# A change to a kernel

A Trainium2 kernel in Tile. Each change is traced through the code before it is run; then its result is given, and at the end why.

## The inputs

From the reference program:

~~~python
D_MODEL = 2048
BATCH = 1
SEQ = 512
DEPTH = 1
HEAD_DIM = 64
A_Q_HEADS = 12
A_KV_HEADS = 4
A_GROUP = A_Q_HEADS // A_KV_HEADS
WINDOW = 128
BLOCK = 128
B_HEADS = 12
C_HEADS = 4
C_HEAD_DIM = 128
MEM_TOKENS = 256
N_BRANCHES = 3
A_WIDTH = A_Q_HEADS * HEAD_DIM
A_KV_WIDTH = A_KV_HEADS * HEAD_DIM
B_WIDTH = B_HEADS * HEAD_DIM
C_WIDTH = C_HEADS * C_HEAD_DIM
EPS = 1e-6
NEG = -1e30
IN_SIZES = (A_WIDTH, A_KV_WIDTH, A_KV_WIDTH, A_WIDTH,
            B_WIDTH, B_WIDTH, B_WIDTH, B_WIDTH, B_HEADS,
            C_WIDTH, C_WIDTH,
            N_BRANCHES * D_MODEL)
IN_WIDTH = sum(IN_SIZES)
IN_OFFSETS = tuple(int(o) for o in np.cumsum(IN_SIZES)[:-1])
kernel_name = "hybrid_swa_fox_memory_gated_block"
_drawn_inputs = setup_inputs
def setup_inputs(seed: int = 0) -> dict:
    key = jax.random.key(seed)
    ks = jax.random.split(key, 20)
    f32 = jnp.float32
    nrm = lambda k, shape: jax.random.normal(k, shape, f32)
    return {
        "x": nrm(ks[0], (BATCH, SEQ, D_MODEL)),
        "mem": nrm(ks[1], (BATCH, MEM_TOKENS, D_MODEL)),
        "norm_gain": 1.0 + 0.02 * nrm(ks[2], (DEPTH, D_MODEL)),
        "mem_norm_gain": 1.0 + 0.02 * nrm(ks[3], (DEPTH, D_MODEL)),
        "w_in": nrm(ks[4], (DEPTH, D_MODEL, IN_WIDTH)) * D_MODEL ** -0.5,
        "b_forget": 3.0 + 0.5 * nrm(ks[5], (DEPTH, B_HEADS)),
        "q_gain_a": 1.0 + 0.02 * nrm(ks[6], (DEPTH, HEAD_DIM)),
        "k_gain_a": 1.0 + 0.02 * nrm(ks[7], (DEPTH, HEAD_DIM)),
        "sinks_a": 0.5 * nrm(ks[8], (DEPTH, A_Q_HEADS)),
        "q_gain_b": 1.0 + 0.02 * nrm(ks[9], (DEPTH, HEAD_DIM)),
        "k_gain_b": 1.0 + 0.02 * nrm(ks[10], (DEPTH, HEAD_DIM)),
        "q_gain_c": 1.0 + 0.02 * nrm(ks[11], (DEPTH, C_HEAD_DIM)),
        "k_gain_c": 1.0 + 0.02 * nrm(ks[12], (DEPTH, C_HEAD_DIM)),
        "w_mem_kv": nrm(ks[13], (DEPTH, D_MODEL, 2 * C_WIDTH)) * D_MODEL ** -0.5,
        "w_branch_a": nrm(ks[14], (DEPTH, A_WIDTH, D_MODEL)) * A_WIDTH ** -0.5,
        "w_branch_b": nrm(ks[15], (DEPTH, B_WIDTH, D_MODEL)) * B_WIDTH ** -0.5,
        "w_branch_c": nrm(ks[16], (DEPTH, C_WIDTH, D_MODEL)) * C_WIDTH ** -0.5,
        "w_out": nrm(ks[17], (DEPTH, D_MODEL, D_MODEL)) * D_MODEL ** -0.5,
    }
def setup_inputs(seed=0):
    import zlib
    import numpy as np
    out = dict(_drawn_inputs(seed))
    spreads = {}
    factors = {'norm_gain': 8.0,
     'mem_norm_gain': 8.0,
     'b_forget': 2.972,
     'q_gain_a': 8.0,
     'k_gain_a': 8.0,
     'sinks_a': 200.0,
     'q_gain_b': 8.0,
     'k_gain_b': 8.0,
     'q_gain_c': 8.0,
     'k_gain_c': 8.0}
    for name, (base, spread) in spreads.items():
        noise = np.random.default_rng([zlib.crc32(name.encode()), seed]).standard_normal(out[name].shape)
        drawn = base * np.exp(spread * noise) if base else spread * noise
        out[name] = __import__('jax').numpy.asarray(drawn.astype(out[name].dtype))
    for name, factor in factors.items():
        out[name] = (out[name] * factor).astype(out[name].dtype)
    return out
~~~

## The kernel

This version passes the check below. Parts that the changes do not touch are left out, as marked.

~~~python
import heapq
import itertools
from contextlib import ExitStack
import numpy as np
import concourse.bass as bass
import concourse.tile as tile
from concourse import mybir
from concourse._compat import with_exitstack
from concourse.masks import make_identity
F32 = mybir.dt.float32
F32R = mybir.dt.float32r
AF = mybir.ActivationFunctionType
# ... lines 13 to 15 left out
P = 128
D = 2048
S = 512
M = 256
KT = D // P
NT = S // P
EPS = 1e-6
# ... lines 23 to 26 left out
UK = 2
# ... lines 28 to 35 left out
def tile_hybrid_block(ctx, tc, xT, x, memT, mem, ng, mng, w_in, b_forget, gqa, gka, sinks, gqb, gkb, gqc, gkc,
                      w_mem, w_a, w_b, w_c, w_out, relm, out):
    nc = tc.nc
    ve, ac, po, pe, sy = nc.vector, nc.scalar, nc.gpsimd, nc.tensor, nc.sync
    cp = ctx.enter_context(tc.tile_pool(name="cp", bufs=1))
    yp = ctx.enter_context(tc.tile_pool(name="yp", bufs=1))
    wp = ctx.enter_context(tc.tile_pool(name="wp", bufs=2))
# ... lines 43 to 49 left out
    ah = [cp.tile([P, UK, S], F32R, name=f"ah{i}", tag=f"ah{i}") for i in range(KT // UK)]
    al = [cp.tile([P, UK, S], F32R, name=f"al{i}", tag=f"al{i}") for i in range(KT // UK)]
    def place(n, name, dtype=F32):
        return yp.tile([P, 2, S], dtype, tag=f"ys{n}", name=name)
    ys = {}
    def ysv(br, i):
        if (br, i // 2) not in ys:
            ys[br, i // 2] = place({"B": 0, "A": 3, "C": 6}[br] + i // 2, f"ys{br}{i // 2}")
        return ys[br, i // 2][:, i % 2, :]
    rstdb = cp.tile([P, S], F32, name="rstdb")
    relt = cp.tile([P, 256], F32, name="relt")
    ngt = cp.tile([P, KT], F32, name="ngt")
    mngt = cp.tile([P, KT], F32, name="mngt")
    ac.dma_start(out=ngt, in_=ng)
    gains = {}
    mhalf = cp.tile([P, 8], F32, name="mhalf")
# ... lines 66 to 86 stand in the diff
    rstd, rstd2, mrstd = rstds[:, 0:NT], rstds[:, NT:2 * NT], rstds[:, 2 * NT:2 * NT + 2]
    cq = cp.tile([P, NT, 12], F32, name="cq")
    cdram = nc.dram_tensor("c_rows", (12, S), F32, kind="Internal").ap()
    ysd = {n: nc.dram_tensor(f"ys_{n}", (k * P, S), F32, kind="Internal").ap() for n, k in (("A", 6), ("B", 6), ("C", 4))}
    gdr = [nc.dram_tensor(f"gates_{i}", (S, D), F32, kind="Internal").ap() for i in range(3)]
    yad = nc.dram_tensor("y_alpha", (D // 2, 1024), F32, kind="Internal").ap()
    xad = nc.dram_tensor("x_alpha", (D // 2, 1024), F32, kind="Internal").ap()
    xbd = nc.dram_tensor("x_beta", (D // 2, 768), F32, kind="Internal").ap()
    cnt = [0]
    agenda, seq = [], itertools.count()
    clock = [0.0]
    def at_slot(t, f):
        heapq.heappush(agenda, (t, next(seq), f))
    def later(dt, f):
        at_slot(clock[0] + dt, f)
    def tick():
        clock[0] += 0.5
        while agenda and agenda[0][0] <= clock[0]:
# ... lines 105 to 116 left out
    class Chain:
        def __init__(self, base, steps):
            self.base = base
            self.steps = list(steps)
            chains.append(self)
        def advance(self):
            while self.steps and self.base + self.steps[0][0] <= clock[0]:
                o, takes, f = self.steps[0]
                if any(free[n] < takes.count(n) for n in takes):
                    self.base = clock[0] + 0.5 - o
# ... lines 127 to 129 left out
                self.steps.pop(0)
                f()
            if not self.steps:
                chains.remove(self)
                chain_end[0] = clock[0]
    def w_tile(which, dtype=F32R):
        return wp.tile([P, 2, 512], dtype, tag=f"w{which}", name=f"w{which}{cnt[0]}")
    def weights(r0, segs, rows):
# ... lines 138 to 140 left out
        for w, c0, cn in segs:
            if rows:
                src = w[r0:r0 + 2 * P, c0:c0 + cn].rearrange("(k p) n -> p k n", p=P)
            else:
                src = w[r0:r0 + P, c0:c0 + 2 * cn].rearrange("p (k n) -> p k n", n=cn)
            sy.dma_start(out=raw[:, :, n:n + cn], in_=src)
            n += cn
        return raw, n
    def w_split(raw, n):
        h, l = w_tile("b"), w_tile("c")
        res = []
        for i in range(2):
            hi, lo = h[:, i, :], l[:, i, :]
            ac.copy(hi[:, :n], raw[:, i, :n])
# ... lines 155 to 164 left out
    class Stream:
# ... lines 166 to 170 left out
        def add(self, name, segs, kind, act, nkt, evac, pre=None):
            banks = {}
            nu = nkt if kind == "mem" else nkt // UK
            for u in range(nu):
                self.units.append((name, segs, kind, act, evac, pre, u, nu, banks))
        def fetch(self, i):
            while self.fetched <= min(i, len(self.units) - 1):
                name, segs, kind, act, evac, pre, u, nu, banks = self.units[self.fetched]
                self.raw[self.fetched] = weights(u * P if kind == "mem" else u * UK * P, segs, kind != "mem")
                self.fetched += 1
        def load(self, i):
            while self.next_load <= min(i, len(self.units) - 1):
                j = self.next_load
                name, segs, kind, act, evac, pre, u, nu, banks = self.units[j]
                if pre is not None and kind != "mem":
                    pre(u)
                if j == 0:
                    self.loaded[j] = first_unit(segs)
                    self.fetched = 1
                else:
                    self.fetch(j)
                    self.loaded[j] = w_split(*self.raw.pop(j))
                    if kind == "mem":
                        pre(u)
                self.next_load += 1
        def run(self, i):
            self.load(i + 1)
            if i >= 8:
                self.fetch(i + 2)
            name, segs, kind, act, evac, pre, u, nu, banks = self.units[i]
            ws = self.loaded.pop(i)
            xh, xl = act(u)
            last = u == nu - 1
            if kind == "mem":
                work = [(2 * c + t, c, 0, t) for c in range(2) for t in range(2)]
            elif last:
                work = [(b, k, k, b) for b in range(4) for k in range(UK)]
            else:
                work = [(b, k, k, b) for k in range(UK) for b in range(4)]
            todo = {}
            for b, w, k, t in work:
                todo[b] = todo.get(b, 0) + 3
                if u == 0 and b not in banks:
                    banks[b] = bank(2 + b // 2, f"{name}_{b}")
            fresh = set(banks) if u == 0 else set()
            seqs = []
            for b, w, k, t in work:
                hi, lo, n = ws[w]
                c = slice(t * P, (t + 1) * P)
                if kind == "chan":
                    pb = banks[b]
                    ops = [(hi[:, c], xh[:, k, :]), (hi[:, c], xl[:, k, :]), (lo[:, c], xh[:, k, :])]
                else:
                    pb = banks[b][:, :n]
                    ops = [(xh[:, k, c], hi[:, :n]), (xh[:, k, c], lo[:, :n]), (xl[:, k, c], hi[:, :n])]
                seqs.append([(b, pb, a, m) for a, m in ops])
            if i == 0:
                seqs = [[q[o] for q in seqs[4 * k:4 * k + 4]] for k in range(UK) for o in range(3)]
            done = 0
            for ops in seqs:
                for b, pb, a, m in ops:
                    todo[b] -= 1
                    pe.matmul(pb, a, m, start=b in fresh, stop=last and not todo[b])
                    fresh.discard(b)
                    done += 1
                    if last and not todo[b]:
                        evac(b, banks[b])
                    if done % 3 == 0:
                        tick()
    st = Stream()
    def act_x(u):
        return ah[u], al[u]
    tok = tc.tile_pool(name="tok", bufs=1)
# ... lines 244 to 250 stand in the diff
        return lambda: ve.scalar_tensor_tensor(out=al[u][:, k, :], in0=t[:, k, :], scalar=g, in1=f32(ah[u][:, k, :]),
                                               op0=ALU.mult, op1=ALU.subtract)
    def first_unit(segs):
        (w, c0, n), = segs
        raw, h, l = w_tile("a", F32), w_tile("b"), w_tile("c")
        t = earlyp.tile([P, UK, S], F32, tag="xraw", bufs=3, name="xraw0")
        res = []
        for k in range(UK):
            sy.dma_start(out=t[:, k, :], in_=xT[k * P:(k + 1) * P, :])
            sy.dma_start(out=raw[:, k, :n], in_=w[k * P:(k + 1) * P, c0:c0 + n])
        for k in range(UK):
            hi, lo = h[:, k, :], l[:, k, :]
            low = x_part(0, t, k)
            ve.tensor_copy(hi[:, :n], raw[:, k, :n])
# ... lines 265 to 271 stand in the diff
            return
        t = earlyp.tile([P, UK, S], F32, tag="xraw", bufs=3, name=f"xraw{u}")
# ... lines 274 to 295 stand in the diff
        rb = sbank("rstd_rows")
        for t in range(NT):
            pe.matmul(rb[:, t * P:(t + 1) * P], bb[:, t, :], ident, start=(t == 0), stop=(t == NT - 1))
        ve.tensor_copy(rstdb, rb)
    def power(out_ap, v, n):
# ... lines 301 to 318 stand in the diff
        n = nh * hd
        r = cp.tile([P, 3, 8], F32, tag="nr", bufs=4, name=f"nr_{name}")
        ss, v, rs = (r[:, i, :nh] for i in range(3))
        tv = t.rearrange("p (h d) -> p h d", d=hd)
        def square():
            j = tokp.tile([P, 512], F32, tag="sc", bufs=2, name=f"sq_{name}")
            ac.activation(j[:, :n], t, AF.Square)
            later(1, lambda: mean(j))
        def mean(j):
            ve.tensor_reduce(ss, j[:, :n].rearrange("p (h d) -> p h d", d=hd), axis=AX.X, op=ALU.add)
            ve.tensor_scalar(v, ss, 1.0 / hd if bare is None else rstd2[:, bare:bare + 1], EPS, op0=ALU.mult, op1=ALU.add)
            power(rs, v, nh)
        def scale():
            if bare is not None:
                ve.tensor_scalar(rs, rs, rstd[:, bare:bare + 1], None, op0=ALU.mult)
            ve.tensor_tensor(tv, tv, rs.unsqueeze(2).to_broadcast([P, nh, hd]), op=ALU.mult)
        later(wait, square)
        later(wait + 3, scale)
    toks = {}
    klt, kcnt = [], [0]
    def evac_qk(key, tag, n, hd, bufs, scale=rstd, nt=NT, after=None, wait=0.5):
        nh = n // hd
        state = {}
        def f(b, pb, c0=0):
            if after is not None:
                after(b, pb)
            if b == 0:
                state["t"] = tokp.tile([P, nt, n], F32, tag=tag, bufs=bufs, name=f"t_{key}")
            t = state["t"]
            if scale is None:
                ac.copy(t[:, b, :], pb[:, c0:c0 + n])
            else:
                ac.activation(t[:, b, :], pb[:, c0:c0 + n], AF.Copy, scale=scale[:, b:b + 1])
            normalise(t[:, b, :], nh, hd, f"{key}{b}", wait, b if scale is None else None)
            if b == nt - 1:
                toks[key] = t
        return f
    def evac_v(key, nh):
        state = {}
        def f(b, pb, c0=0):
            if b == 0:
                state["v"] = tokp.tile([P, NT, nh, P], F32R, tag="V", bufs=1, name=f"V_{key}")
            v = state["v"]
            n = nh * 64
            src = pb[:, c0:c0 + n].rearrange("p (h d) -> p h d", d=64)
            ac.activation(v[:, b, :, 0:64], src, AF.Copy, scale=rstd[:, b:b + 1])
            ve.scalar_tensor_tensor(out=v[:, b, :, 64:128], in0=src, scalar=rstd[:, b:b + 1],
                                    in1=f32(v[:, b, :, 0:64]), op0=ALU.mult, op1=ALU.subtract)
            if b == NT - 1:
                toks[key] = v
        return f
    fl = cp.tile([P, NT, 12], F32, name="fl")
    def evac_f(b, pb):
        ve.scalar_tensor_tensor(out=fl[:, b, :], in0=pb[:, 384:396], scalar=rstd[:, b:b + 1], in1=bfor,
                                op0=ALU.mult, op1=ALU.add)
        if b == NT - 1:
            later(5, forget)
    def forget():
        def T(n):
            return earlyp.tile([P, NT * 12], F32, name=f"f_{n}")
        xv = fl.rearrange("p t h -> p (t h)")
        a, e, d, r, s, z, q, lf = (T(n) for n in "aedrszql")
        ops = [lambda: ve.scalar_tensor_tensor(out=a, in0=xv, scalar=-1.0, in1=xv, op0=ALU.mult, op1=ALU.max),
               lambda: ac.activation(e, a, AF.Exp, scale=-1.0),
# ... lines 383 to 387 left out
               lambda: ve.tensor_scalar(q, z, 1.0 / 15, None, op0=ALU.mult)]
        for c in (13, 11, 9, 7, 5, 3):
            ops.append(lambda c=c: ve.scalar_tensor_tensor(out=q, in0=q, scalar=1.0 / c, in1=z, op0=ALU.add, op1=ALU.mult))
        ops += [lambda: ve.scalar_tensor_tensor(out=q, in0=q, scalar=1.0, in1=s, op0=ALU.add, op1=ALU.mult),
                lambda: ve.tensor_scalar(d, xv, 0.0, None, op0=ALU.min),
                lambda: ve.scalar_tensor_tensor(out=lf, in0=q, scalar=-2.0, in1=d, op0=ALU.mult, op1=ALU.add)]
        for n, f in enumerate(ops):
# ... lines 395 to 397 left out
    def forget_rows(lfv):
# ... lines 399 to 401 left out
        for t in range(NT):
            pe.transpose(tp[:12, t * P:(t + 1) * P], lfv[:, t, :], ident)
        rows = earlyp.tile([12, S], F32, name="f_rows")
        ve.tensor_copy(rows, tp[:12, :])
        zero = earlyp.tile([12, S], F32, name="f_zero")
        po.memset(zero, 0.0)
        cr = earlyp.tile([12, S], F32, name="f_cum")
        ve.tensor_tensor_scan(cr, rows, zero, 0.0, op0=ALU.add, op1=ALU.add)
        sy.dma_start(out=cdram, in_=cr)
        later(5, lambda: forget_cols(cr))
    def forget_cols(cr):
        free["T"] -= 1
        later(1, lambda: release("T"))
        tq = tbank("f_tq")
        for t in range(NT):
            pe.transpose(tq[:, t * 12:(t + 1) * 12], cr[:, t * P:(t + 1) * P], ident[:12, :12])
        ve.tensor_copy(cq.rearrange("p t h -> p (t h)"), tq[:, :48])
    class Attn:
        pass
    at = Attn()
    def tbank(name):
        return bank(0, name)
    def sbank(name):
        return bank(1, name)
# ... lines 426 to 432 left out
    def q_stack(tb, half, g, name, n=S):
        q = at.p.tile([P, S], F32R, tag="Q", bufs=3, name=name)
        r = slice(half * 64, half * 64 + 64)
        ac.activation(q[0:64, :], tb[r, :], AF.Copy, scale=g[r, :])
        later(1, lambda: ve.scalar_tensor_tensor(out=q[64:128, :], in0=tb[r, :], scalar=g[r, :], in1=f32(q[0:64, :]),
                                                 op0=ALU.mult, op1=ALU.subtract))
        return q
    def k_stack(tb, half, g, name):
        kh = at.p.tile([P, S], F32R, tag="KH", bufs=3, name=name)
# ... lines 442 to 444 left out
        ac.activation(kh[0:64, :], tb[r, :], AF.Copy, scale=g[r, :])
        later(1, lambda: ve.scalar_tensor_tensor(out=kl[0:64, :], in0=tb[r, :], scalar=g[r, :], in1=f32(kh[0:64, :]),
                                                 op0=ALU.mult, op1=ALU.subtract))
        ac.activation(kh[64:128, :], tb[r, :], AF.Copy, scale=g[r, :])
        return kh, kl
    def split(dst_hi, dst_lo, src):
        ac.copy(dst_hi, src)
        def low():
            ve.tensor_tensor(dst_lo, src, f32(dst_hi), op=ALU.subtract)
            release("T")
        later(0.5, low)
    def pv_out(av, dst, half, name):
        def copy():
            tmp = tokp.tile([P, 512], F32, tag="sc", bufs=2, name=name)
            ac.copy(tmp[0:64, :], av[64:128, :])
# ... lines 460 to 468 left out
    def scaled(p, den, i):
        ve.reciprocal(den[:, 4 + i:5 + i], den[:, i:i + 1])
        po.tensor_scalar(p, p, den[:, 4 + i:5 + i], None, op0=ALU.mult)
    def head_B(h, kv):
        s = {}
        def s1(i):
# ... lines 475 to 482 left out
            sb = sbank(f"sB{h}_{i}")
# ... lines 484 to 486 left out
            ve.tensor_tensor_reduce(out=pi, in0=sb[:, :n], in1=bi[:, :n], scale=-1.0, scalar=3.0e38,
                                    op0=ALU.add, op1=ALU.min, accum_out=nm)
            release("bias")
            later(0.5, lambda: ac.activation(pi, pi, AF.Exp, bias=nm, scale=-1.0, accum_out=den[:, i:i + 1]))
# ... lines 491 to 493 left out
            bi = at.p.tile([P, S], F32, tag="bias", bufs=2, name=f"biB{h}_{i}")
# ... lines 495 to 524 left out
        steps = [(o[2], ["bias"], lambda: sb(0)), (o[3], ["bias"], lambda: sb(1)), (o[4], ["P"], lambda: s1(0)),
                 (o[5], [], lambda: s1(1)), (o[6], ["bias"], lambda: sb(2)), (o[7], ["bias"], lambda: sb(3)),
# ... lines 527 to 531 left out
    def head_A(h, kv):
        s = {}
        def s1(pr):
            q, kh, kl, v, hv = kv()
            if pr == 0:
                bi = s["bi"] = at.p.tile([P, S], F32, tag="bias", bufs=2, name=f"biA{h}")
                po.tensor_scalar(bi[:, :256], relt, -float(slopes[h]), None, op0=ALU.mult)
                p = at.p.tile([P, 1280], F32, tag="P", bufs=2, name=f"pA{h}")
                s["den"] = cp.tile([P, 16], F32, tag="den", bufs=2, name=f"denA{h}")
                s["p"] = p[:, :1028].rearrange("p (i k) -> p i k", k=257)
                ve.tensor_copy(s["p"][:, :, 256:257], nsink[:, h:h + 1].unsqueeze(1).to_broadcast([P, NT, 1]))
            bi, den, pv = s["bi"], s["den"], s["p"]
            sb = sbank(f"sA{h}_{pr}").rearrange("p (i k) -> p i k", k=256)
# ... lines 545 to 547 left out
            for i in (2 * pr, 2 * pr + 1):
                c = P if i == 0 else 0
                nm = den[:, 8 + i:9 + i]
                ve.tensor_tensor_reduce(out=pv[:, i, c:256], in0=sb[:, i % 2, c:], in1=bi[:, c:256], scale=-1.0,
                                        scalar=nsink[:, h:h + 1], op0=ALU.add, op1=ALU.min, accum_out=nm)
                later(0.5, lambda i=i, c=c, nm=nm: ac.activation(
                    pv[:, i, c:257], pv[:, i, c:257], AF.Exp, bias=nm, scale=-1.0, accum_out=den[:, i:i + 1]))
                later(2, lambda i=i, c=c: scaled(pv[:, i, c:256], den, i))
        def s2(g):
# ... lines 557 to 562 left out
            for j in (2 * g, 2 * g + 1):
                pe.transpose(tb[:, c:c + P], pv[:, j, 128:256], ident)
                c += P
                if j < NT - 1:
# ... lines 567 to 570 left out
        def s3():
            q, kh, kl, v, hv = kv()
            av = avbank(f"avA{h}")
            for j in (0, 2, 1, 3):
                n = 256 if j < 3 else 128
                for w, t in enumerate((s["hi"], s["lo"])):
# ... lines 577 to 584 left out
    def head_C(h, kv):
        s = {}
        def s1(pr):
            qh, ql, kh, kl, vh, vl = kv()
            if pr == 0:
                p = at.p.tile([P, 1280], F32, tag="P", bufs=2, name=f"pC{h}")
# ... lines 591 to 593 left out
            sb = sbank(f"sC{h}_{pr}").rearrange("p (i k) -> p i k", k=M)
# ... lines 595 to 602 left out
            for i in (2 * pr, 2 * pr + 1):
                later(0.5, lambda i=i: ac.activation(pv[:, i, :], sb[:, i % 2, :], AF.Exp, bias=nm[:, i % 2:i % 2 + 1],
                                                     scale=1.0, accum_out=den[:, i:i + 1]))
                later(2, lambda i=i: scaled(pv[:, i, :], den, i))
        def s2(j):
# ... lines 608 to 612 left out
            for i in range(NT):
                pe.transpose(tb[:, i * P:(i + 1) * P], pv[:, i, j * P:(j + 1) * P], ident)
            split(s["hi"][:, j * S:(j + 1) * S], s["lo"][:, j * S:(j + 1) * S], tb)
        def s3():
# ... lines 617 to 620 left out
            for j in range(2):
                ph, pl = s["hi"][:, j * S:(j + 1) * S], s["lo"][:, j * S:(j + 1) * S]
# ... lines 623 to 626 left out
            later(1, lambda: ac.copy(y, av))
# ... lines 628 to 633 left out
    def plan(bases, heads):
        t0 = clock[0]
        for base, steps in zip(bases, heads, strict=True):
            Chain(t0 + base, steps)
    def heads_B(part):
        cache = {}
        def prep(pr, which):
            if which == "q":
                cb = at.p.tile([P, 2, S], F32, tag="cb", bufs=2, name=f"cb{part}{pr}")
                for e in range(2):
                    h = part * 6 + 2 * pr + e
                    sy.dma_start(out=cb[:, e, :], in_=cdram[h:h + 1, :].partition_broadcast(P))
                cache[pr, "c"] = cb
            src = toks[f"{which}B{part}"]
            tb = heads_T(src, pr * P, NT, f"t{which}B{part}{pr}")
            f, g = (q_stack, "qb") if which == "q" else (k_stack, "kb")
            cache[pr, which] = [f(tb, e, gains[g], f"{which}B{part}{pr}{e}") for e in range(2)]
            later(1, lambda: release("T"))
        def mk(hl):
            def kv():
                q, k = cache[hl // 2, "q"][hl % 2], cache[hl // 2, "k"][hl % 2]
                return q, k[0], k[1], toks[f"vB{part}"], hl, cache[hl // 2, "c"][:, hl % 2, :]
            pre = [(STEPS_B[0], ["T", "Q", "Q", "cb"], lambda: prep(hl // 2, "q")),
                   (STEPS_B[1], ["T", "KH", "KH", "KL", "KL"], lambda: prep(hl // 2, "k"))] if hl % 2 == 0 else []
            return pre + head_B(part * 6 + hl, kv)
        return [mk(hl) for hl in range(6)]
    def heads_A():
        qc_, kc_ = {}, {}
        def prep_q(h):
            part, pr = h // 6, (h % 6) // 2
            tq = heads_T(toks[f"qA{part}"], pr * P, NT, f"tqA{h}")
            qc_[h // 2] = [q_stack(tq, e, gains["qa"], f"qA{h}{e}") for e in range(2)]
            later(1, lambda: release("T"))
        def prep_k(g):
            tk = heads_T(toks["kA"], (g // 2) * P, NT, f"tkA{g}")
            kc_[g] = k_stack(tk, g % 2, gains["ka"], f"kA{g}")
# ... lines 670 to 678 left out
    def heads_C():
        cache = {}
        def prep_q(h):
            tq = heads_T(toks[f"qC{h // 2}"], (h % 2) * P, NT, f"tqC{h}")
            qh = at.p.tile([P, S], F32R, tag="Q", bufs=3, name=f"qhC{h}")
            ql = at.p.tile([P, S], F32R, tag="Q", bufs=3, name=f"qlC{h}")
            ac.activation(qh, tq, AF.Copy, scale=gains["qc"])
            later(1, lambda: ve.scalar_tensor_tensor(out=ql, in0=tq, scalar=gains["qc"], in1=f32(qh),
                                                     op0=ALU.mult, op1=ALU.subtract))
            cache["q", h] = (qh, ql)
            later(1, lambda: release("T"))
        def prep_k(h):
            tk = heads_T(toks["mk"], h * P, 2, f"tkC{h}")
            kh = at.p.tile([P, S], F32R, tag="KH", bufs=3, name=f"khC{h}")
            kl = at.p.tile([P, S], F32R, tag="KH", bufs=3, name=f"klC{h}")
            ac.activation(kh[:, :M], tk[:, :M], AF.Copy, scale=gains["kc"])
            later(1, lambda: ve.scalar_tensor_tensor(out=kl[:, :M], in0=tk[:, :M], scalar=gains["kc"],
                                                     in1=f32(kh[:, :M]), op0=ALU.mult, op1=ALU.subtract))
            cache["k", h] = (kh[:, :M], kl[:, :M])
            later(1, lambda: release("T"))
        def mk(h):
            def kv():
                return cache["q", h] + cache["k", h] + toks["mv"]
            return [(STEPS_C[0], ["T", "Q", "Q"], lambda: prep_q(h)), (STEPS_C[1], ["T", "KH", "KH"], lambda: prep_k(h))] + head_C(h, kv)
        return [mk(h) for h in range(4)]
    def two(f, g, split_at):
        def e(b, pb):
            f(b, pb, 0)
            g(b, pb, split_at)
        return e
# ... lines 709 to 715 stand in the diff
        st.add(f"vB{part}", [(w_in, VB + c, 384)], "tok", act_x, KT, evac_v(f"vB{part}", 6))
    b_chunks(0)
    n_p1 = len(st.units)
    b_chunks(1)
    n_p2 = len(st.units)
    for part in range(2):
        st.add(f"qA{part}", [(w_in, QA + part * 384, 384)], "tok", act_x, KT, evac_qk(f"qA{part}", "tq", 384, 64, 2))
    st.add("kvA", [(w_in, KA, 512)], "tok", act_x, KT, two(evac_qk("kA", "tk", 256, 64, 1), evac_v("vA", 4), 256))
    n_p3 = len(st.units)
    mact = {}
    def load_m(k0):
        if k0 == 0:
            mem_acts(0)
        if k0 % 2 == 1 and k0 + 1 < KT:
            mem_acts((k0 + 1) // 2)
    def mem_acts(u):
        t = tokp.tile([P, 512], F32, tag="sc", bufs=2, name=f"mraw{u}")
        tv = t.rearrange("p (k n) -> p k n", k=UK)
        sy.dma_start(out=tv, in_=memT[u * UK * P:(u + 1) * UK * P, :].rearrange("(k p) n -> p k n", p=P))
        hl = place(6 + u % 2, f"mhl{u}", F32R)
        h, l = (hl[:, i, :].rearrange("p (k n) -> p k n", k=UK) for i in range(2))
        mact[u] = (h, l)
        def part(k):
            g = mngt[:, u * UK + k:u * UK + k + 1]
            ac.activation(h[:, k, :], tv[:, k, :], AF.Copy, scale=g)
            later(0.5, lambda: ve.scalar_tensor_tensor(out=l[:, k, :], in0=tv[:, k, :], scalar=g, in1=f32(h[:, k, :]),
                                                       op0=ALU.mult, op1=ALU.subtract))
        for k in range(UK):
            if u == 0:
                part(k)
            else:
                later(1 + 0.5 * k, lambda k=k: part(k))
    ev_mk = evac_qk("mk", "tkC", 512, 128, 1, scale=mrstd, nt=2, wait=3)
    mvs = {}
    def evac_m(b, pb):
# ... lines 751 to 757 left out
        ac.activation(v[:, 0, t, :], pb, AF.Copy, scale=mrstd[:, t:t + 1])
        ve.scalar_tensor_tensor(out=v[:, 1, t, :], in0=pb, scalar=mrstd[:, t:t + 1], in1=f32(v[:, 0, t, :]),
                                op0=ALU.mult, op1=ALU.subtract)
        if t == 1:
            toks["mv"] = (v[:, 0], v[:, 1])
    ev_c = [evac_qk(f"qC{i}", "tq", 256, 128, 2) for i in range(2)]
    zorder = (("B", 0), ("B", 2), ("B", 4), ("A", 0), ("A", 2), ("A", 4), ("C", 0), ("C", 2))
    zcol = {"A": ZA, "B": ZB, "C": ZC}
    def evac_z(c):
        state, mul = {}, []
        def f(b, pb):
# ... lines 769 to 772 left out
            if e == 0:
                state[b] = (at.p.tile([P, 2, S], F32, tag="cb", bufs=2, name=f"z{br}{i}") if c < 2
                            else place(b // 2, f"z{br}{i}"))
            z = state[b - e]
            ve.tensor_tensor(z[:, e, :], pb, rstdb, op=ALU.mult)
            if e == 0:
                return
            later(1.5 + 1.5 * b if c == 3 else 0.5, lambda: ve.tensor_tensor(y, y, z, op=ALU.mult))
            def last():
                ve.tensor_tensor(y, y, z, op=ALU.mult)
                sy.dma_start(out=ysd[br][i * P:(i + 2) * P, :].rearrange("(k p) n -> p k n", p=P), in_=y)
            mul.append((z, last))
            if b == 3:
                tail = c == 3
                later(8 if tail else 1, lambda: [ac.activation(z, z, AF.Sigmoid) for z, _ in mul])
# ... lines 788 to 794 left out
    st.add("mem", [(w_mem, 0, 512)], "mem", lambda u: tuple(a[:, u % UK:u % UK + 1, :] for a in mact[u // UK]), KT,
# ... lines 796 to 812 left out
    def fetch_x(xs, u, dram):
        sy.dma_start(out=xs, in_=dram[u * 2 * P:(u + 1) * 2 * P, :].rearrange("(k p) n -> p k n", p=P))
    def blocks(xs):
        return xs.rearrange("p k (t n) -> p (k t) n", t=2)
    def parts(hi, lo, src, dt=0.5):
        ac.copy(hi, src)
        later(dt, lambda: ve.tensor_tensor(lo, src, f32(hi), op=ALU.subtract))
# ... lines 820 to 826 left out
        ve.tensor_tensor(out, a, b, op=ALU.add)
    def sub(out, a, b):
        ve.tensor_tensor(out, a, b, op=ALU.subtract)
    def plan_sums(t0):
        def one(u, n):
            xa, xb = (place(i, f"x{i}s{u}").rearrange("p k (t n) -> p (k t) n", t=2) for i in (n, n + 1))
            a, s1, s2, d = (xa[:, i, :] for i in range(4))
            s3, c, s4, b = (xb[:, i, :] for i in range(4))
            rows = [slice((2 * u + k) * P, (2 * u + k + 1) * P) for k in range(2)]
            halves = [slice(0, 256), slice(256, 512)]
            for dst, k, h in ((a, 0, 0), (b, 0, 1), (c, 1, 0), (d, 1, 1)):
                sy.dma_start(out=dst, in_=xT[rows[k], halves[h]])
            def norm(dst, k, h):
                ve.scalar_tensor_tensor(out=dst, in0=dst, scalar=ngt[:, 2 * u + k:2 * u + k + 1],
                                        in1=rstdb[:, halves[h]], op0=ALU.mult, op1=ALU.mult)
            def store():
                r = slice(u * P, (u + 1) * P)
                sy.dma_start(out=xad[r, :].rearrange("p (k n) -> p k n", n=256), in_=xa)
                sy.dma_start(out=xbd[r, :].rearrange("p (k n) -> p k n", n=256), in_=xb[:, 0:3, :])
            steps = [lambda: (norm(a, 0, 0), norm(b, 0, 1)), lambda: (norm(c, 1, 0), norm(d, 1, 1)),
                     lambda: (add(s1, b, d), sub(s2, s1, a)), lambda: (sub(s3, a, b), sub(s4, c, s2)), store]
            for i, f in enumerate(steps):
                later(5.5 + 1.5 * i, f)
        for u in range(NP):
            at_slot(t0 + (0, 9, 18, 27, 44, 72, 100, 128)[u], lambda u=u: one(u, 3 + 2 * (u % 2)))
    class Late:
        def __init__(self):
            self.units = []
            self.done = {"load": 0, "sums": 0, "early": 0, "split": 0}
# ... lines 856 to 859 left out
        def run(self, lo, hi):
            for i in range(lo, hi):
                self.step("load", i + 3)
                self.step("split", i + 1)
                later(0.5, lambda: self.step("sums", i + 2))
                later(2, lambda: self.step("early", i + 2))
                self.units[i].run()
# ... lines 867 to 879 left out
    class Product:
# ... lines 881 to 883 left out
        def load(self):
            w, c, k = self.dram, self.c, 2 * self.u * P
            if self.pre is not None:
                self.pre(self.u)
            self.raw = raw = raw_tile()
            if self.second:
                sy.dma_start(out=raw[:, 0:2, :], in_=w[k + P:k + 2 * P, c:c + 1024].rearrange("p (a n) -> p a n", a=2))
                sy.dma_start(out=raw[:, 2, :], in_=w[k:k + P, c + 512:c + 1024])
            else:
                sy.dma_start(out=raw[:, 0:2, :], in_=w[k:k + P, c:c + 1024].rearrange("p (a n) -> p a n", a=2))
                sy.dma_start(out=raw[:, 2:4, :], in_=w[k + P:k + 2 * P, c:c + 1024].rearrange("p (a n) -> p a n", a=2))
# ... lines 895 to 903 left out
        def half(self, n):
# ... lines 905 to 907 left out
            src = self.raw[:, some[0]:some[-1] + 1:max(some[-1] - some[0], 1), :]
# ... lines 909 to 917 left out
        def run(self):
            u = self.u
            xh, xl = ay[u] if self.second else ax[u]
            count = [0]
            for n, (m, xa, wa) in enumerate(SECOND if self.second else FIRST):
                hi, lo = self.w[wa]
                for t in range(2):
                    if u == 0:
                        self.banks[m, t] = bank(self.tags[n], f"{m}_{wcnt[0]}_{t}")
                    o = self.banks[m, t]
                    c = slice(t * P, (t + 1) * P)
                    for i, (x, w) in enumerate(((xh, hi), (xl, hi), (xh, lo))):
                        mm(count, o, x[:, xa, c], w, start=(u == 0 and i == 0), stop=(u == NP - 1 and i == 2))
                    if u == NP - 1:
                        self.done(m, t, o)
    class Blocks:
        def __init__(self, w, c, tags, finish, resid=None):
# ... lines 935 to 1002 left out
    def plan_x(left):
# ... lines 1004 to 1007 left out
        def beta(u):
# ... lines 1009 to 1011 left out
            sy.dma_start(out=xs, in_=xbd[u * P:(u + 1) * P, :].rearrange("p (k n) -> p k n", n=256))
            later(5, lambda: parts(*y_tiles(u, "x"), xs, 1))
        t0 = left - 32
        for u in range(NP):
            later(max(0, t0 - 16 + 2.5 * u), lambda u=u: beta(u))
            later(t0 - 0.5 + 4 * u, lambda u=u: alpha(u))
        for dt, what, i in ((11, "load", 0), (15, "load", 1), (19, "load", 2), (21, "sums", 0), (23, "sums", 1), (25, "sums", 2),
                            (28, "early", 0)):
            later(t0 + dt, lambda what=what, i=i: late.step(what, i))
        later(left - 2.5, lambda: late.step("split", 0))
        later(left - 0.5, lambda: late.step("early", 1))
    def gates(gi, cpair):
        c = cpair * 1024
        def finish(h, t, r):
            def fin():
                ac.activation(r, r, AF.Sigmoid)
                ac.dma_start(out=gdr[gi][tiles_of(t)[h], c:c + 1024].rearrange("p (a n) -> p a n", a=2), in_=r)
            later(4, fin)
        turn = 3 * (len(late.units) // (2 * NP))
        tags = [(turn + n) % 4 for n in range(4)]
        b = Blocks(w_in, GATE + gi * D + c, (tags, tags), finish)
# ... lines 1033 to 1041 left out
    def plan_ys():
        def one(br, p, q):
            xs = place(3 + q % 2, f"y{br}{p}")
            fetch_x(xs, p, ysd[br])
            def two():
                h = cp.tile([P, UK, S], F32R, tag=f"ah{q}", name=f"ysh{q}")
                l = cp.tile([P, UK, S], F32R, tag=f"al{q}", name=f"ysl{q}")
# ... lines 1049 to 1055 left out
    class Branch:
        def __init__(self, cg, bi, p, banks, g):
            self.cg, self.bi, self.p, self.banks, self.g = cg, bi, p, banks, g
        def load(self):
            br, w, npair, gi, base = BR[self.bi]
            self.raw = raw_tile()
            sy.dma_start(out=self.raw[:, 0:2, :],
                         in_=w[self.p * 2 * P:(self.p + 1) * 2 * P, self.cg * 512:(self.cg + 1) * 512]
                         .rearrange("(k p) n -> p k n", p=P))
# ... lines 1065 to 1068 left out
        def split(self):
# ... lines 1070 to 1072 left out
            if self.p == 0:
                for i in range(2):
                    t = r_tile(f"g{br}")
                    sy.dma_start(out=t, in_=gdr[gi][i * 2 * P:(i + 1) * 2 * P, self.cg * 512:(self.cg + 1) * 512]
                                 .rearrange("(b p) n -> p b n", p=P))
                    self.g[2 * i], self.g[2 * i + 1] = t[:, 0, :], t[:, 1, :]
        def run(self):
            br, w, npair, gi, base = BR[self.bi]
            xh, xl = y_split[base + self.p]
            first, last = self.p == 0, self.p == npair - 1
            if first:
                self.banks["tags"] = tags = ((2, 3), (0, 1))[ucnt[0] % 2]
                for b in range(4):
                    self.banks[b] = bank(tags[b // 2], f"u{br}{self.cg}_{b}")
                ucnt[0] += 1
            count = [0]
            for b in range(4):
                c = slice(b * P, (b + 1) * P)
                for k in range(2):
                    for i, (x, wt) in enumerate(((xh, self.hi), (xl, self.hi), (xh, self.lo))):
                        mm(count, self.banks[b], x[:, k, c], wt[:, k, :], start=(first and k == 0 and i == 0),
                           stop=(last and k == 1 and i == 2))
                if last:
                    self.evac(b)
            if self.cg == 3 and last and self.bi == 0:
                plan_y()
        def evac(self, b):
            o, g = self.banks[b], self.g[b]
            if self.bi == 0:
# ... lines 1102 to 1104 left out
                ve.tensor_tensor(y_acc[b], o, g, op=ALU.mult)
                return
            y = y_acc[b]
            ve.tensor_tensor(g, o, g, op=ALU.mult)
            if self.bi == 1:
                po.tensor_tensor(y, y, g, op=ALU.add)
# ... lines 1111 to 1114 left out
    def plan_y():
        def one(u):
            xs = blocks(place(3 + u % 2, f"ya{u}"))
            sy.dma_start(out=xs, in_=yad[u * P:(u + 1) * P, :].rearrange("p (k n) -> p k n", n=256))
# ... lines 1119 to 1121 left out
    def flip(cg, y, tags):
# ... lines 1123 to 1131 left out
        def out(u, banks):
# ... lines 1133 to 1135 left out
            for dst, j, h in ((b, 0, 1), (d, 1, 1), (a, 0, 0), (c, 1, 0)):
                ac.copy(dst, banks[j][:, h * 256:(h + 1) * 256])
            def sums():
# ... lines 1139 to 1142 left out
                if cg < 3:
                    sy.dma_start(out=yad[u * P:(u + 1) * P, :].rearrange("p (k n) -> p k n", n=256), in_=xa)
# ... lines 1145 to 1150 left out
    for cg in range(4):
        for bi, (br, w, npair, gi, base) in enumerate(BR):
# ... lines 1153 to 1156 left out
    def outputs(cpair, tags):
        c = cpair * 1024
        cols = slice(c, c + 1024)
        def finish(h, t, r):
            (ac if h else sy).dma_start(out=out[tiles_of(t)[h], cols].rearrange("p (a n) -> p a n", a=2), in_=r)
        return Blocks(w_out, c, tags, finish, resid=x)
# ... lines 1163 to 1167 left out
            for t in range(2):
                later(7 + 2 * t, lambda t=t: left.add_resid(0, t))
    left.plan(1, left.second_1)
    left.plan(0, left.first_2, left_resid)
    right.plan(0, right.first_1)
    right.plan(1, right.second_2, lambda u: right.load_resid() if u == 0 else None)
    def run(lo, hi):
        for k in range(lo, hi):
            st.run(k)
    manual = tc.manual_schedule(engines={mybir.EngineType.PE, mybir.EngineType.DVE, mybir.EngineType.Activation, mybir.EngineType.Pool})
    manual.__enter__()
    wz = earlyp.tile([P, S], F32R, name="wz")
    ve.memset(rstdb, 0.0)
    ve.tensor_copy(wz, rstdb)
    wb = tbank("warm_up")
# ... lines 1183 to 1195 stand in the diff
    for e in range(2):
        kt = at.p.tile([P, S], F32R, name=f"kl{e}", tag=f"kl{e}")
        po.memset(f32(kt[64:128, :]), 0.0)
        klt.append(kt)
    plan(BASES_B[0], heads_B(0))
    run(n_p1, n_p2)
    plan(BASES_B[1], heads_B(1))
    run(n_p2, n_p3)
    plan(BASES_A, heads_A())
    run(n_p3, n_p4)
    plan(BASES_C, heads_C())
    k = n_p4
    while k < n_p5 - 8 and (chains or k < n_p4 + 10 or clock[0] < chain_end[0] + 1.5):
        run(k, k + 1)
        k += 1
# ... lines 1211 to 1213 left out
    with tc.tile_pool(name="gp", bufs=1) as pool:
        gp.append(pool)
        plan_x(4 * (n_p5 - k))
        run(k, n_p5)
        late.run(0, n_gates - 8)
        plan_ys()
        late.run(n_gates - 8, len(late.units))
        flush()
        manual.__exit__(None, None, None)
_NAMES = ["xT", "x", "memT", "mem", "ng", "mng", "w_in", "b_forget", "gqa", "gka", "sinks", "gqb", "gkb", "gqc", "gkc",
          "w_mem", "w_a", "w_b", "w_c", "w_out", "relm"]
def kernel(**inputs):
    import concourse.bacc as bacc
    from concourse.bass_utils import run_bass_kernel_spmd
    def layer(n):
        return np.asarray(inputs[n])[0]
    xi, mi = layer("x"), layer("mem")
    rel = np.arange(P)[:, None] + P - np.arange(2 * P)[None, :]
    relm = np.where((rel >= 0) & (rel < P), rel, 1e33).astype(np.float32)
    vals = {
        "xT": xi.T, "x": xi, "memT": mi.T, "mem": mi,
        "ng": layer("norm_gain").reshape(KT, P).T, "mng": layer("mem_norm_gain").reshape(KT, P).T,
        "w_in": layer("w_in"), "b_forget": layer("b_forget").reshape(1, 12), "sinks": layer("sinks_a").reshape(1, 12),
        "gqa": layer("q_gain_a").reshape(64, 1), "gka": layer("k_gain_a").reshape(64, 1),
        "gqb": layer("q_gain_b").reshape(64, 1), "gkb": layer("k_gain_b").reshape(64, 1),
        "gqc": layer("q_gain_c").reshape(128, 1), "gkc": layer("k_gain_c").reshape(128, 1),
        "w_mem": layer("w_mem_kv"), "w_a": layer("w_branch_a"), "w_b": layer("w_branch_b"), "w_c": layer("w_branch_c"),
        "w_out": layer("w_out"), "relm": relm,
# ... lines 1242 to 1244 left out
    for n in _NAMES:
        a = np.ascontiguousarray(vals[n])
        arrays[f"in_{n}_dram"] = a
        args[n] = nc.dram_tensor(f"in_{n}_dram", a.shape, mybir.dt.from_np(a.dtype), kind="ExternalInput").ap()
    out = nc.dram_tensor("out_0_dram", (S, D), F32, kind="ExternalOutput").ap()
# ... lines 1250 to 1252 left out
    return r.results[0]["out_0_dram"].reshape(1, S, D)
~~~

## The check

Each version is built for the chip and then run in the instruction-level simulator with its race detector on. The run must end, and the outputs must be finite and agree with the reference within bounds. A version can fail by a data race, a semaphore race, a deadlock, NaN or inf, wrong values, a read of memory that it has not written, or a refusal by the build. The simulator fills memory that was never written with NaN and refuses most reads of bytes that still belong to an earlier tile. Tile gives a tile its slot at its first write; tiles of one tag take their slots in the order in which the code first writes them, while other ready work may be reordered; a deadlock over slots is found when the kernel is built.

## Change 1, to the kernel above

~~~diff
--- before.py
+++ after.py
@@ -66,21 +66,23 @@
     po.memset(mhalf, -0.5)
     ac.activation(relt[:, :8], mhalf, AF.Exp)
     def late_constants():
-        sy.dma_start(out=mngt, in_=mng)
-        sy.dma_start(out=bfor, in_=b_forget.partition_broadcast(P))
-        sy.dma_start(out=nsink, in_=sinks.partition_broadcast(P))
-        later(20, lambda: po.tensor_scalar(nsink, nsink, -1.0, None, op0=ALU.mult))
-        sy.dma_start(out=relt, in_=relm)
-        for name, g, d in (("qa", gqa, 64), ("ka", gka, 64), ("qb", gqb, 64), ("kb", gkb, 64), ("qc", gqc, 128), ("kc", gkc, 128)):
+        def gain(name, g, d):
             t = cp.tile([P, 1], F32, name=f"g_{name}")
             for o in range(0, P, d):
                 sy.dma_start(out=t[o:o + d, :], in_=g)
             if name[0] == "q":
                 t2 = cp.tile([P, 1], F32, name=f"gs_{name}")
-                later(20, lambda t=t, t2=t2, d=d: ve.tensor_scalar(t2, t, float(np.float32(d) ** np.float32(-0.5)), None,
-                                                                   op0=ALU.mult))
+                later(8, lambda t=t, t2=t2: ve.tensor_scalar(t2, t, float(np.float32(d) ** np.float32(-0.5)), None, op0=ALU.mult))
                 t = t2
             gains[name] = t
+        steps = [lambda: sy.dma_start(out=bfor, in_=b_forget.partition_broadcast(P))]
+        steps += [lambda a=a: gain(*a) for a in (("qb", gqb, 64), ("kb", gkb, 64))]
+        steps += [lambda: sy.dma_start(out=nsink, in_=sinks.partition_broadcast(P)),
+                  lambda: sy.dma_start(out=relt, in_=relm), lambda: sy.dma_start(out=mngt, in_=mng),
+                  lambda: po.tensor_scalar(nsink, nsink, -1.0, None, op0=ALU.mult)]
+        steps += [lambda a=a: gain(*a) for a in (("qa", gqa, 64), ("ka", gka, 64), ("qc", gqc, 128), ("kc", gkc, 128))]
+        for i, f in enumerate(steps):
+            later(3 * i, f)
     nsink = cp.tile([P, 12], F32, name="nsink")
     bfor = cp.tile([P, 12], F32, name="bfor")
     rstds = cp.tile([P, 16], F32, name="rstds")
@@ -244,7 +246,6 @@
     tokp = tok.__enter__()
     early = tc.tile_pool(name="early", bufs=1)
     earlyp = early.__enter__()
-    acc = earlyp.tile([P, UK, S], F32, name="acc")
     def x_part(u, t, k):
         g = ngt[:, u * UK + k:u * UK + k + 1]
         ac.activation(ah[u][:, k, :], t[:, k, :], AF.Copy, scale=g)
@@ -265,7 +266,6 @@
             ve.tensor_sub(lo[:, :n], raw[:, k, :n], f32(hi[:, :n]))
             low()
             res.append((hi, lo, n))
-        later(1, lambda: ac.activation(acc, t, AF.Square))
         return res
     def load_x(u):
         if u == 0:
@@ -274,22 +274,22 @@
         sy.dma_start(out=t, in_=xT[u * UK * P:(u + 1) * UK * P, :].rearrange("(k p) n -> p k n", p=P))
         for k in range(UK):
             x_part(u, t, k)()
-        sq = earlyp.tile([P, UK, S], F32, tag="xsq", bufs=2, name=f"xsq{u}")
-        def square():
-            ac.activation(sq, t, AF.Square)
-            po.tensor_tensor(acc, acc, sq, op=ALU.add)
-        later(1.5, square)
-    def x_norm():
-        ones = earlyp.tile([P, 2], F32, name="ones")
-        po.memset(ones, 1.0)
-        b = sbank("x_ss")
-        ve.tensor_tensor(acc[:, 0, :], acc[:, 0, :], acc[:, 1, :], op=ALU.add)
-        for t in range(NT):
-            pe.matmul(b[:, 2 * t:2 * t + 2], acc[:, 0, t * P:(t + 1) * P], ones, start=(t == 0), stop=(t == NT - 1))
-        v = earlyp.tile([P, NT], F32, name="v_x")
-        ve.tensor_scalar(v, b[:, :2 * NT].rearrange("p (t c) -> p t c", c=2)[:, :, 0], 1.0 / D, EPS, op0=ALU.mult, op1=ALU.add)
-        power(rstd, v, NT)
-        later(2, lambda: ve.scalar_tensor_tensor(out=rstd2, in0=rstd, scalar=1.0 / 64, in1=rstd, op0=ALU.mult, op1=ALU.mult))
+    def square_sums(src, t, c, ss):
+        r = earlyp.tile([P, 1024], F32, tag="xtok", bufs=4, name=f"xt{t}{c}")
+        sy.dma_start(out=r, in_=src[t * P:(t + 1) * P, c * 1024:(c + 1) * 1024])
+        later(6, lambda: ac.activation(r, r, AF.Square, accum_out=ss[:, t, c:c + 1]))
+    def root(ss, out_ap, n):
+        v = earlyp.tile([P, n], F32, name=f"v_{n}")
+        ve.tensor_tensor(v, ss[:, :, 0], ss[:, :, 1], op=ALU.add)
+        ve.tensor_scalar(v, v, 1.0 / D, EPS, op0=ALU.mult, op1=ALU.add)
+        power(out_ap, v, n)
+    def x_norm(t0):
+        ss = earlyp.tile([P, NT, 2], F32, name="ss_x")
+        for n in range(2 * NT):
+            at_slot(t0 + 3 * n, lambda n=n: square_sums(x, n // 2, n % 2, ss))
+        at_slot(t0 + 6 * NT + 5, lambda: root(ss, rstd, NT))
+        at_slot(t0 + 6 * NT + 7, lambda: ve.scalar_tensor_tensor(out=rstd2, in0=rstd, scalar=1.0 / 64, in1=rstd, op0=ALU.mult,
+                                                                 op1=ALU.mult))
     def x_rows():
         bb = earlyp.tile([P, NT, P], F32, name="rstd_cols")
         ve.tensor_copy(bb, rstd.unsqueeze(2).to_broadcast([P, NT, P]))
@@ -301,18 +301,9 @@
         po.tensor_tensor(out_ap, v, mhalf[:, :n], op=ALU.pow)
     def mem_norm(t0):
         ss = earlyp.tile([P, 2, 2], F32, name="ss_m")
-        def load(t, c):
-            r = earlyp.tile([P, 1024], F32, tag="xtok", bufs=2, name=f"xt{t}{c}")
-            sy.dma_start(out=r, in_=mem[t * P:(t + 1) * P, c * 1024:(c + 1) * 1024])
-            later(10, lambda: ac.activation(r, r, AF.Square, accum_out=ss[:, t, c:c + 1]))
-        def finish():
-            v = earlyp.tile([P, 2], F32, name="v_m")
-            ve.tensor_tensor(v, ss[:, :, 0], ss[:, :, 1], op=ALU.add)
-            ve.tensor_scalar(v, v, 1.0 / D, EPS, op0=ALU.mult, op1=ALU.add)
-            power(mrstd, v, 2)
         for k in range(4):
-            at_slot(t0 + 6 * k, lambda k=k: load(k // 2, k % 2))
-        at_slot(t0 + 32, finish)
+            at_slot(t0 + 4 * k, lambda k=k: square_sums(mem, k // 2, k % 2, ss))
+        at_slot(t0 + 24, lambda: root(ss, mrstd, 2))
     def qk_tile(name, tag, n, bufs):
         return tokp.tile([P, NT, n], F32, tag=tag, bufs=bufs, name=name)
     def normalise(t, nh, hd, name, wait, bare=None):
@@ -709,7 +700,7 @@
     def b_chunks(part):
         c = part * 384
         st.add(f"qB{part}", [(w_in, QB + c, 384)], "tok", act_x, KT,
-               evac_qk(f"qB{part}", "tq", 384, 64, 2, **({} if part else {"scale": None, "wait": 12})),
+               evac_qk(f"qB{part}", "tq", 384, 64, 2, **({} if part else {"scale": None, "wait": 25})),
                None if part else load_x)
         segs = [(w_in, KB + c, 384)] + ([] if part else [(w_in, FB, 12)])
         st.add(f"kB{part}", segs, "tok", act_x, KT, evac_qk(f"kB{part}", "tk", 384, 64, 1, after=None if part else evac_f))
@@ -1183,13 +1174,12 @@
     for _ in range(5):
         pe.matmul(wb, wz[:, :P], wz, start=True, stop=True)
     st.load(1)
-    at_slot(20, late_constants)
-    at_slot(36.5, x_norm)
-    run(0, 8)
-    mem_norm(clock[0] + 4)
-    later(20, x_rows)
-    plan_sums(clock[0] + 26)
-    run(8, n_p1)
+    at_slot(40, late_constants)
+    x_norm(20)
+    at_slot(56, x_rows)
+    mem_norm(60)
+    run(0, n_p1)
+    at_slot(58, lambda: plan_sums(60))
     early.__exit__(None, None, None)
     atp = tc.tile_pool(name="at", bufs=1)
     at.p = atp.__enter__()
~~~

### Trace

1. The hunks in order.
- `late_constants`: its one burst of DMAs becomes `steps`, emitted by `later(3 * i, f)`; touches `bfor`, `nsink`, `relt`, `mngt` and the gain tiles in `cp`.
- `acc` in `earlyp` goes, with the Square into it in `first_unit` and the `xsq` squares in `load_x`.
- The old `x_norm` goes, with its PE matmuls in the `x_ss` bank. New: `square_sums` (tag `xtok`, bufs 4), `root`, and `x_norm(t0)` from row-major `x`.
- `mem_norm` reuses `square_sums` and `root`.
- `qB0` gets `wait` 25 in place of 12.
- The driver: `late_constants` at 40, `x_norm(20)`, `x_rows` at 56, `mem_norm(60)`, one `run(0, n_p1)`, then `plan_sums` queued after the run.

2. The clock. `tick` adds 0.5 for every three matmuls. A "tok" unit has 8 work items of 3 matmuls: 24 matmuls, 8 ticks, 4.0 of clock. `nkt // UK` is 8 units per product; `b_chunks(0)` adds qB0, kB0 and vB0, so `n_p1` is 24. `run(0, 8)` ends at 32 and `run(0, n_p1)` at 96. The old driver therefore called `plan_sums(58)` before the units from 8 on.

3. Norm of x. `square_sums` is queued at 20, 23, ..., 41; the squares follow 6 later, at 26 to 47. `root(ss, rstd, NT)` is at 49, `rstd2` at 51 and `x_rows` at 56. Are all eight `ss` columns written first? `n // 2` runs 0..3 and `n % 2` covers both; the last accumulator is emitted at 47. `root` adds the two columns, scales by 1/D and adds EPS. The square in place on `r` is an ordinary SBUF activation. With two DMAs per 6 units and bufs 4, the load at 32 is the fifth and needs the slot of the load at 20, whose Square is emitted at 26. Closed.

4. Who reads `rstd` and `rstd2`? The qB0 evacuations happen in unit 7, about 29 to 32, with `scale=None`; `square` follows 25 later, at 54 or after, and `mean` reads `rstd2[:, bare:bare + 1]` one later. `rstd2` is emitted at 51. The kB0 evacuations, in unit 15 (60 to 64), read `rstd` from 49. `rstdb` was zeroed by the warm-up and is rewritten at 56; `plan_sums` uses it later. Closed by those times.

5. Constants. The eleven steps land at 40, 43, ..., 70. `bfor` at 40 precedes `evac_f` near 61. `qb` loads at 43 and scales at 51; `kb` loads at 46; both are used after 96. `nsink` loads at 49 and is negated at 58; `relt` is at 52; `mngt` is at 55. `qa`, `ka`, `qc` and `kc` end at 70, with the last scale at 75. The `a=a` and `i` bindings are by value or by argument. `gain` stores `t2` in `gains` at its load, and the scaling is emitted before any head. Closed.

6. Memory norm. Loads are at 60, 64, 68 and 72, squares at 66 to 78, and `root` is at 84, which is before 96, so `earlyp` is still open. The `v_4` and `v_2` tiles differ in name. `mrstd` is read only in the memory product. For space, `acc` (4 KiB) and two `xsq` (8 KiB) leave while two more `xtok` (8 KiB) arrive; `early` shrinks. Closed.

7. `plan_sums`. The line `at_slot(58, lambda: plan_sums(60))` stands after `run(0, n_p1)`, so the clock is already 96. Does it merely run late? At the next tick, 96.5, the entry at 58 is due. It queues `one(u, 3 + 2 * (u % 2))` at `60 + (0, 9, 18, 27, 44, ...)`: 60, 69, 78, 87, 104, 132, 160 and 188. The loop is `while agenda and agenda[0][0] <= clock[0]`, so u = 0, 1, 2 and 3, all in the past, also fire in that tick. The rest of `tick` is left out; the printed condition admits all four.

8. What the four calls take. `place(i, ...)` uses tag `ys{i}` in `yp`, which has `bufs=1`. u = 0 takes ys3 and ys4, u = 1 takes ys5 and ys6, u = 2 takes ys3 and ys4 again, u = 3 takes ys5 and ys6 again. The first writes are the input DMAs `sy.dma_start(out=dst, in_=xT[...])`, issued at once in `one`. So the load of `x3s2` needs the slot of `x3s0`, which is freed only after every accessor of `x3s0`, including the arithmetic and `store`.

9. Where are u = 0's accessors? `later(5.5 + 1.5 * i, f)` counts from 96.5: step 0 at 102, step 1 at 103.5, step 2 at 105, step 3 at 106.5, `store` at 108. All four calls share these times, and the heap breaks ties by `seq`. The DVE program order is then:
- at 102: norms a, b of u0, then u1, u2, u3;
- at 103.5: norms c, d of u0, u1, u2, u3;
- at 105 and 106.5: the `add` and `sub` of each.

10. Can the scheduler move u0's later steps ahead of u2's norm? `norm`, `add` and `sub` are `ve` instructions, and `manual = tc.manual_schedule(engines={... DVE ...})` covers DVE, so the code's order stands there. The Trainium skill's PSUM page says VectorE's queue is strict FIFO, so the chip cannot overtake either. The `norm(a, 0, 0)` of u2 reads in place the bytes that its DMA brings.

11. The cycle. DVE's u2 norm at 102 waits for the DMA into `x3s2`. That DMA waits for the release of `x3s0`. The release waits for u0's c, d norms and sums at 103.5 to 106.5 and for the stores. Those DVE instructions stand behind the u2 norm. Reordering DMAs on `sy` does not help, since the cycle runs through DVE order and slot release alone. u1 against u3 on ys5 and ys6 closes the same way.

12. Was the spacing safe before? With base 58 the calls came at 58, 67, 76 and 85; u0's store at 58 + 11.5 = 69.5 preceded u2 at 76. The offsets of 18 between users of one tag exceeded 11.5. Now the distance is zero. u = 4 at 104 also comes before u2's store at 108, a second overlap on ys3 and ys4.

13. Weighing. The norms, constants and memory sums close. The late queueing of `plan_sums` collapses four staggered calls into one tick and puts two generations of one-slot tiles in interleaved DVE order. The cycle holds on every schedule and should surface at the build as a deadlock over slots, before any value is computed. The remaining doubt is the unseen part of `tick`.

Verdict before the run: it deadlocks (chance of passing: 5 in 100).

### Result

The version deadlocked.

~~~text
DeadlockException: Deadlock detected!
Tile x3s2_1207 (needed by I-1209, InstDMACopy from kernel.py::829) is waiting for a slot of tag 'ys3' of pool 'yp' (bufs=1); all of that tag's slots are held by x3s0_1195.
Tile x4s2_1208 (needed by I-1210, InstDMACopy from kernel.py::829) is waiting for a slot of tag 'ys4' of pool 'yp' (bufs=1); all of that tag's slots are held by x4s0_1196.
Tile x5s3_1213 (needed by I-1215, InstDMACopy from kernel.py::829) is waiting for a slot of tag 'ys5' of pool 'yp' (bufs=1); all of that tag's slots are held by x5s1_1201.
Tile x6s3_1214 (needed by I-1216, InstDMACopy from kernel.py::829) is waiting for a slot of tag 'ys6' of pool 'yp' (bufs=1); all of that tag's slots are held by x6s1_1202.
Tile biB0_2_1449 (needed by I-1450, InstTensorScalarPtr from kernel.py::486) is waiting for a slot of tag 'bias' of pool 'at' (bufs=2); all of that tag's slots are held by biB0_0_1365, biB0_1_1398.
Tile cb02_1933 (needed by I-1934, InstDMACopy from kernel.py::636) is waiting for a slot of tag 'cb' of pool 'at' (bufs=2); all of that tag's slots are held by cb00_1242, cb01_1562.
Tile wa29_1388 (needed by I-1389, InstDMACopy from kernel.py::148) is waiting for a slot of tag 'wa' of pool 'wp' (bufs=2); all of that tag's slots are held by wa27_1258, wa28_1327.
If the tiles on a line above must be live at the same time, raise bufs= for their tag or give some of them another tag.
  line 1240, in kernel: with tile.TileContext(nc) as tc:
~~~

## Trying a fix

Steps 7 to 11 found it: `plan_sums` is queued after `run(0, n_p1)`. In the message, x3s2 and x4s2 wait on slots held by x3s0 and x4s0, and x5s3 and x6s3 on x5s1 and x6s1. The queueing line must stand before the run.

~~~diff
--- before.py
+++ after.py
@@ -1179,6 +1179,6 @@
     at_slot(56, x_rows)
     mem_norm(60)
+    at_slot(58, lambda: plan_sums(60))
     run(0, n_p1)
-    at_slot(58, lambda: plan_sums(60))
     early.__exit__(None, None, None)
     atp = tc.tile_pool(name="at", bufs=1)
~~~

The calls now fire at 60, 69, 78 and 87, then 104, 132, 160 and 188. Each store comes 11.5 later, and users of one tag are at least 18 apart, so no norm precedes its slot's last use. `x_rows` at 56 precedes the first norm at 65.5. No tile is added. The bias, cb and wa29 waits look like followers of the blocked DVE. A second fault in the retimed norms, constants or left-out lines remains possible. Chance of passing: 88 in 100.

The patched version passed the check.

The run confirms the moved line: the patched version passed in the simulator, and was not run on a chip. It cures the fault with no added dependency and gives up no part of the change. The try's "must stand before the run" is too strong: by the printed offsets, a base later than the clock at which `plan_sums` is called also keeps users of one tag at least 18 apart. The pass shows no second fault hidden behind the first.

## Why change 1 failed

The deciding rule is Tile's: a slot is freed only after its tile's last accessor. The code adds `bufs=1` for `yp` and a manual order on DVE, so a later tile's norm ahead of an earlier tile's sums can never be satisfied. Before the change, `plan_sums(clock[0] + 26)` was called at clock 32, so every start time still lay ahead and the 18-unit gaps held.

On a chip. The build stops while the instructions are being ordered, so no program exists and nothing reaches a chip.

The trace in hindsight. Steps 7 to 11 decided it: late firing, shared one-slot tags and interleaved DVE order.

Step 4 is false in "at 54 or after": qB0's first evacuation comes at 28.5, so its `square` is at 53.5 and `mean` at 54.5. The finding there stands, since `rstd2` is emitted at 51.

Step 7 noted that the rest of `tick` is left out; the result settles that doubt, as the four calls did collide. Step 12 named a second overlap, u = 4 at 104 before u = 2's store at 108. It closes no cycle on DVE by itself, since u = 4's first norm, at 109.5, stands after u = 2's last sums at 106.5. The patched version lacks it: u = 2 starts at 78 and stores at 89.5, before 104.

To carry over. When a change moves a call that queues staggered work on an emission clock, compute the clock at the moment of the call: start times already past fire together, and the gaps that kept users of a one-slot tag apart vanish.
